# A change to a kernel

A Trainium2 kernel in raw Bass. Each change is traced through the code before it is run; then its result is given, and at the end why.

## The inputs

From the reference program:

~~~python
D_MODEL = 1024
BATCH = 1
SEQ = 256
DEPTH = 1
HG_HEADS = 4
HG_KDIM = 128
HG_VDIM = 128
HG_WIDTH = HG_HEADS * HG_KDIM
CHUNK = 32
LRU_WIDTH = 512
LRU_BLOCKS = 8
LRU_BLOCK_DIM = LRU_WIDTH // LRU_BLOCKS
CONV_WIDTH = 4
LRU_C = 8.0
D_MIX = HG_WIDTH + LRU_WIDTH
D_IN = 4 * HG_WIDTH + 2 * LRU_WIDTH
D_FF = -(-8 * D_MODEL // (3 * 256)) * 256
EPS = 1e-6
D_MIX_2 = D_MODEL
HEAD_DIM = 64
RET_WIDTH = D_MIX_2 // 2
SB_WIDTH = D_MIX_2 - RET_WIDTH
N_RET_HEADS = RET_WIDTH // HEAD_DIM
N_SB_HEADS = SB_WIDTH // HEAD_DIM
RET_CHUNK = 128
SB_BLOCK = 128
ROPE_BASE = 10000.0
IN_COLS = 4 * RET_WIDTH + 3 * SB_WIDTH
N_KEYS = 128
N_EXPERTS = N_KEYS * N_KEYS
PEER_HEADS = 8
PEER_TOPK = 16
PEER_QDIM = 256
PEER_HALF = PEER_QDIM // 2
PEER_BLOCK = 128
_drawn_inputs = setup_inputs
def setup_inputs(seed=0):
    out = dict(first_inputs(seed))
    for name, value in second_inputs(seed + 1).items():
        if name != "x":
            out[name + "_2"] = value
    return out
def setup_inputs(seed=0):
    import zlib
    import numpy as np
    out = dict(_drawn_inputs(seed))
    spreads = {}
    factors = {'hg_norm_w': 3.828,
     'lru_ba': 38.463,
     'lru_bx': 24.39,
     'sb_q_gain_2': 2.954,
     'sb_k_gain_2': 2.955,
     'ffn_norm_w': 3.146}
    for name, (base, spread) in spreads.items():
        noise = np.random.default_rng([zlib.crc32(name.encode()), seed]).standard_normal(out[name].shape)
        drawn = base * np.exp(spread * noise) if base else spread * noise
        out[name] = __import__('jax').numpy.asarray(drawn.astype(out[name].dtype))
    for name, factor in factors.items():
        out[name] = (out[name] * factor).astype(out[name].dtype)
    return out
~~~

## The kernel

This version passes the check below. Parts that the changes do not touch are left out, as marked.

~~~python
import math
from contextlib import ExitStack
import numpy as np
import concourse.bass as bass
from concourse import mybir
ALU = mybir.AluOpType
ACT = mybir.ActivationFunctionType
F32 = mybir.dt.float32
F32R = mybir.dt.float32r
U32 = mybir.dt.uint32
I32 = mybir.dt.int32
AX_X = mybir.AxisListType.X
T = 256
D = 1024
KD = D // 128
# ... lines 16 to 75 left out
    def up(self, name):
        self.n += 1
        assert self.value.setdefault(name, self.n) == self.n, name
        return self.sem, 1
    def at(self, name):
        return self.sem, self.value.get(name, 1)
# ... lines 82 to 100 left out
def build(nc, xT, vecs, cst, decay, pos, w_in, w_out, w_gu, w_down, ada, w_in2, w_out2, w_q, w_iv, w_sv, w_rv, subk, lru_w,
          peer, out):
    ctx = ExitStack()
    with ctx:
# ... lines 105 to 114 left out
        arena = sb("arena", 14 * 1024)
# ... lines 116 to 123 left out
        xn = sb("xn", 2048)
# ... lines 125 to 129 left out
        rstd = sb("rstd", 512)
# ... lines 131 to 137 left out
        def blk(i, n=1024):
            return arena[:, i * 1024:i * 1024 + n]
        def v3(ap, m):
            return ap.rearrange("p (n m) -> p n m", m=m)
# ... lines 142 to 151 left out
        hk = lambda k: one_(hT, k)
        xk = lambda k: one_(xn, k)
# ... lines 154 to 158 left out
        MUL, ADD, SUB, MAX, MIN = ALU.mult, ALU.add, ALU.subtract, ALU.max, ALU.min
# ... lines 160 to 166 left out
        PN, AN, VN = (Steps(sem(n)) for n in ("s_pe_norm", "s_act_norm", "s_dve_norm"))
# ... lines 168 to 178 left out
        ALL = [HI, LOV, USED, XHI, XLO, GHI, GLO, PN, AN, VN, PH, AH, VH, PL, AL, VL, PG, AG, VG, PM, AM, VM, PS, AS, VS,
               PR, AR, VR, PQ, AQ, VQ, VT, VTI, AE, VD, AD, PU, VO]
        units, place, nth, before, last, groups = [], [], [], [], {}, []
# ... lines 182 to 228 left out
        at = len(units) + len(units) % 2
# ... lines 230 to 265 left out
        g1s, g2s = small[:, 112:120], small[:, 120:128]
        sf, ff, kk, lf, bb, eb, kdec, qs, qdec, vtok, kstT, scT = (blk(i) for i in range(12))
        Sst = arena[:, 12 * 1024:14 * 1024]
        lx, xc, lg, gs = xn[:, 0:1024], xn[:, 1024:2048], bb, qs
        la_, th_, a_, ig_ = kk, lx, ff, lf
        gx = sq[:, 1024:2048]
        posi = arena[:, 13 * 1024:13 * 1024 + T].bitcast(I32)
        accm, acct, x1s = arena[:, 2 * 1024:8 * 1024], blk(9, 3 * 1024), blk(6, 2048)
        sgm = [arena[:, i * T:(i + 1) * T] for i in range(4)]
        sub = [subk_sb[:, 0:1024], subk_sb[:, 1024:2048]]
        r1, r2 = one_(rstd, 0), one_(rstd, 1)
        rq2, rk2, sbq, sbk, rv, sv, rgs = (blk(i) for i in range(7))
        scR = [arena[:, 7 * 1024 + i * 384:7 * 1024 + (i + 1) * 384] for i in range(4)]
        w9 = 9 * 1024 - 512
        az, be, st = ([arena[:, w9 + (4 * a + i) * 384:w9 + (4 * a + i + 1) * 384] for i in range(4)] for a in range(3))
        raw, tmp, yr, ys = sq[:, 0:1024], sq[:, 1024:2048], xn[:, 0:1024], xn[:, 1024:2048]
        SC = [blk(0, 2048), blk(2, 2048)]
        h2t, x2t, g2b = [blk(4), blk(5)], sq[:, 0:1024], subk_sb[:, 0:1024]
        pk = arena[:, 8 * 1024:11 * 1024]
        dgr = [arena[:, 11 * 1024 + i * 128:11 * 1024 + (i + 1) * 128] for i in range(8)]
        gated_out = blk(2)
        xg = [arena[:, 2 * 1024 + 129 * k:2 * 1024 + 129 * (k + 1)] for k in range(KD)]
# ... lines 288 to 297 left out
        rows_at = [ring_sb[:, p * 2048:(p + 1) * 2048] for p in range(SLOTS // 2)] + [blk(6, 2048), xn[:, :]]
# ... lines 299 to 331 left out
        def pe(e):
# ... lines 333 to 354 left out
            def gemm(us, name, until, mid=None, fresh=None):
                b = bank(until)
                where[name] = b
                if fresh is not None:
                    for u in us:
                        e.wait_ge(*HI.at(u))
                    for k in range(KD):
                        for i, u in enumerate(us):
# ... lines 363 to 366 left out
                            mm = e.matmul(o, lo_w(u)[:, kc(k)], hi_of(k), start=False, stop=k == KD - 1, skip_group_check=True)
                            if k == KD - 1:
                                mm.then_inc(*USED.up(u))
                    return
                for i, u in enumerate(us):
                    o = one_(pb[b], i)
                    e.wait_ge(*HI.at(u))
                    for k in range(KD):
                        product(o, u, kc(k), k, hi_of, lo_of, k == 0, False)
                    e.wait_ge(*rest_of(u))
                    for k in range(KD - 1):
                        e.matmul(o, lo_w(u)[:, kc(k)], hi_of(k), start=False, stop=False)
                    e.matmul(o, lo_w(u)[:, kc(KD - 1)], hi_of(KD - 1), start=False, stop=True).then_inc(*USED.up(u))
                    if i == 0 and mid is not None:
                        mid()
            def gemm_tok(us4, name, until, mid=None):
                bs = [bank((until[0], (until[1], tile))) for tile in range(2)]
                where[name] = bs
                for i, u in enumerate(us4):
# ... lines 386 to 389 left out
                    for kk_ in range(2):
                        k, cols = 2 * i + kk_, slice(kk_ * 512, (kk_ + 1) * 512)
                        for tile in range(2):
# ... lines 393 to 395 left out
                            mm = e.matmul(o, hi_of(k)[:, tok], lo_w(u)[:, cols], start=False, stop=k == KD - 1)
                    mm.then_inc(*USED.up(u))
            def sums(name, keep, until):
# ... lines 399 to 401 left out
                e.wait_ge(*VN.at((name, "part", 6)))
# ... lines 403 to 406 left out
            def plain_sums():
                b = where["x1"] = bank((AN, "x1ln"))
                e.wait_ge(*VN.at(("x1", "part", 2)))
# ... lines 410 to 519 left out
            residual(U_wo, "wo", VN, hg_norm)
# ... lines 521 to 529 left out
            for i in range(4):
                bank((VN, ("dn", 2 * i + 1)), 4 + i)
# ... lines 532 to 686 left out
            def out_half(tile, i, ks, o):
                for j, u in enumerate(U_wo2[2 * i:2 * i + 2]):
                    if tile == 0 and ks[0] == 4:
                        e.wait_ge(*landed(u))
                    for k in ks:
                        if tile == 0 and i == 0 and j == 0:
                            e.wait_ge(*(VS.at(("o", k // 2 - 2)) if k >= 4 else VR.at(("yg", k))))
                        mm = e.matmul(o[:, j * 128:(j + 1) * 128], slot(u)[:, kc(k)], xk(k)[:, tile * 128:(tile + 1) * 128],
# ... lines 695 to 703 left out
            for i in range(4):
                bank((VN, ("wo2", 2 * i + 1, 0)), outs[i])
# ... lines 706 to 710 left out
            def first_query(ks):
                for k in ks:
                    e.wait_ge(*VN.at(("n3", "xg", k)))
                    for j in range(2):
                        if k == 0:
                            e.wait_ge(*landed(U_wq[j]))
                        mm = e.matmul(pb[where["qry", 0, 0]][:, j * 129:(j + 1) * 129], slot(U_wq[j])[:, kc(k)], xg[k],
                                      start=k == 0 and j == 0, stop=k == KD - 1, skip_group_check=True)
                if ks[-1] == KD - 1:
# ... lines 720 to 722 left out
            b = where["n3", 0] = bank((AN, ("n3", "ln", 0)))
            e.wait_ge(*VN.at(("n3", "part", 6)))
            e.matmul(pb[b][:, 0:128], c_("ones"), sq[:, 0:128], start=True, stop=False)
            e.wait_ge(*AN.at(("n3", "sq", 7)))
            e.matmul(pb[b][:, 0:128], c_("ones"), one_(sq, sq_slot(7))[:, 0:128], start=False, stop=True).then_inc(*PN.up(("n3", 0)))
            first_query(range(4, 8))
            b = where["rtok"] = bank((AN, "rtok"))
            e.wait_ge(*AN.at(("n3", "rstd", 0)))
            e.matmul(pb[b][:, 0:1], rstd[:, 0:128], c_("ident")[:, 0:1], start=True, stop=True).then_inc(*PN.up("rtok"))
# ... lines 732 to 734 left out
            def query_tile(h, tile):
                b = where["qry", h, tile] = bank((AQ, ("qry", h, tile)))
                for k in range(KD):
                    e.wait_ge(*AN.at(("n3", "full", k, tile)))
                    for j in range(2):
# ... lines 740 to 742 left out
                        mm = e.matmul(pb[b][:, j * 128:(j + 1) * 128], slot(u)[:, kc(k)], xk(k)[:, tile * 128:(tile + 1) * 128],
                                      start=k == 0 and j == 0, stop=k == KD - 1, skip_group_check=True)
                        if k == KD - 1 and tile == 1:
                            mm.then_inc(*USED.up(u))
                        elif k == KD - 1 and j == 1:
                            mm.then_inc(*PQ.up(("qry", h)))
            def query_half(h, j):
# ... lines 750 to 753 left out
                for k in range(KD):
                    mm = e.matmul(one_(pb[where["qry", h]], j), slot(u)[:, kc(k)], xk(k), start=k == 0, stop=k == KD - 1)
# ... lines 756 to 804 left out
            turned(xk, 0, ("h2t", 0))
# ... lines 806 to 809 left out
            def second_sums():
                b = where["n3", 1] = bank((AN, ("n3", "ln", 1)))
                e.wait_ge(*AN.at(("n3", "squares")))
                for k in range(KD):
                    mm = e.matmul(pb[b][:, 0:128], c_("ones"), one_(sq, k)[:, 128:256], start=k == 0, stop=k == KD - 1)
                mm.then_inc(*PN.up(("n3", 1)))
            for i in range(NB + 1):
# ... lines 817 to 833 left out
                if i == 10:
                    turned(xk, 1, ("h2t", 1))
                if i == 13:
                    gate_rows()
                if i in (28, 60):
                    turned(hk, i // 32, ("x2t", i // 32))
        def act(e):
# ... lines 841 to 850 left out
            def square(name, k):
                if k == 7:
                    e.wait_ge(*VN.at((name, "part", 1)))
                e.activation(one_(sq, sq_slot(k)), hk(k), ACT.Square,
# ... lines 855 to 859 left out
            def inv_root(name):
                e.wait_ge(*AN.at((name, "ln")))
                e.activation(one_(rstd, 0), one_(stdt, 0), ACT.Exp, scale=-0.5).then_inc(*AN.up((name, "rstd")))
            def x_hi(name, shift=None):
                for k in range(KD):
                    e.wait_ge(*VN.at((name, "xn", k)))
                    if shift is None:
                        e.activation(hi_of(k), xk(k), ACT.Copy).then_inc(*XHI.up((name, k)))
                    else:
                        e.activation(hi_of(k), xk(k), ACT.Identity, bias=shift(k)).then_inc(*XHI.up((name, k)))
# ... lines 870 to 872 left out
            def residual(us8, name, between):
# ... lines 874 to 878 left out
                for i in range(4):
# ... lines 880 to 882 left out
                    for j in range(2):
                        e.wait_ge(*VN.at((name, 2 * i + j)))
                        square({"wo": "n1", "wo2": "n3"}[name], 2 * i + j)
# ... lines 886 to 890 left out
            for k in range(KD):
# ... lines 892 to 987 left out
            def hg_norm():
                for hp in range(2):
# ... lines 990 to 994 left out
                    e.activation(half(rstd, 0), half(stdt, 0), ACT.Exp, scale=-0.5).then_inc(*AH.up(("hr", hp)))
# ... lines 996 to 1026 left out
            for i in range(4):
                for n in (2 * i, 2 * i + 1):
                    e.wait_ge(*VN.at(("dn", n)))
# ... lines 1030 to 1032 left out
            e.activation(r2, one_(stdt, 0), ACT.Exp, scale=-0.5).then_inc(*AN.up(("n2", "rstd")))
# ... lines 1034 to 1082 left out
            for i in range(2):
                e.wait_ge(*USED.at(U_sk[2 * i + 1]))
                e.activation(half(sbk, i), pb[where["sk", i]][:, :], ACT.Copy).then_inc(*AS.up(("sk", i)))
                group_rms(("k", i), ("q", i), (half(sbk, i), ("sk", i)), lambda: take1((U_sk[2:4], U_sv[0:2])[i]))
            take(U_sv[2:4])
            e.wait_ge(*USED.at(U_dn[NF - 1]))
            for i in range(2):
                e.dma_start(sub[i], subk[:, i * 1024:(i + 1) * 1024]).then_inc(s_sub, 16)
            e.wait_ge(*USED.at(U_sv[3]))
            for tile in range(2):
                e.activation(half(sv, tile), pb[where["sv"][tile]][:, :], ACT.Copy).then_inc(*AS.up(("sv", tile)))
            sb_pair(0)
            take(U_rq[0:2])
            for i in range(2):
                e.activation(x1s[:, i * 1024:(i + 1) * 1024], hT[:, i * 1024:(i + 1) * 1024], ACT.Square).then_inc(*AN.up(("x1", "sq", i)))
            copy_raw("rq", U_rq, 0)
            sb_pair(2)
            take(U_rq[2:4])
            copy_raw("rq", U_rq, 1)
            sb_pair(4)
            take(U_rk[0:2])
            copy_raw("rk", U_rk, 0)
            sb_pair(6)
            take(U_rk[2:4])
            copy_raw("rk", U_rk, 1)
            e.wait_ge(*PN.at("x1"))
            e.activation(one_(stdt, 0), pb[where["x1"]][:, 0:T], ACT.Ln, scale=1.0 / D, bias=c_("eps")).then_inc(*AN.up("x1ln"))
            e.wait_ge(*AN.at("x1ln"))
            e.activation(r1, one_(stdt, 0), ACT.Exp, scale=-0.5).then_inc(*AN.up("r1"))
            sb_pair(8)
            take(U_rv[0:2])
            take(U_rv[2:4])
            e.wait_ge(*USED.at(U_rv[3]))
            for tile in range(2):
                e.activation(half(rv, tile), pb[where["rv"][tile]][:, :], ACT.Copy).then_inc(*AR.up(("rv", tile)))
            def sb_norm(i):
                e.wait_ge(*PS.at(("out", 4 * i + 3)))
                e.activation(half(ys, i), pb[6 + i][:, :], ACT.Copy).then_inc(*AS.up(("ys", i)))
                group_rms(("o", i), ("k", i), (half(ys, i), ("ys", i)))
            def ret_mean(i):
                e.wait_ge(*PR.at(("out", 4 * i + 3)))
                e.activation(half(yr, i), pb[4 + i][:, :], ACT.Copy).then_inc(*AR.up(("yr", i)))
            sb_norm(0)
            take(U_rg[0:2])
            sb_norm(1)
            e.wait_ge(*USED.at(U_rg[1]))
            e.activation(half(rgs, 0), pb[where["rg", 0]][:, :], ACT.Copy).then_inc(*AR.up(("rg", 0)))
            ret_mean(0)
            ret_mean(1)
            take(U_rg[2:4])
            for i in range(2):
                e.wait_ge(*VR.at(("yc", i)))
                e.wait_ge(*VS.at(("o", i)))
                e.activation(half(tmp, i), half(yr, i), ACT.Square).then_inc(*AR.up(("yn", "sq", i)))
            for i in range(2):
                e.wait_ge(*PR.at(("yn", i)))
                e.activation(half(tmp, i), pb[where["yn", i]][:, :], ACT.Ln, bias=c_("eps")).then_inc(*AR.up(("yn", "ln", i)))
                e.wait_ge(*AR.at(("yn", "ln", i)))
                e.activation(half(tmp, i), half(tmp, i), ACT.Exp, scale=-0.5).then_inc(*AR.up(("yn", "r", i)))
            e.preload_act_table_set(SIGM)
            e.wait_ge(*VR.at(("rk", "out", 0)))
            e.activation(half(raw, 0), half(rgs, 0), ACT.Sigmoid).then_inc(*AR.up(("rgs", 0)))
            e.wait_ge(*USED.at(U_rg[3]))
            e.wait_ge(*VR.at(("rk", "out", 1)))
            e.activation(half(raw, 1), pb[where["rg", 1]][:, :], ACT.Sigmoid).then_inc(*AR.up(("rgs", 1)))
            e.preload_act_table_set(LNEXP)
            def n3_root(tile):
                cols = slice(tile * 128, (tile + 1) * 128)
                e.wait_ge(*PN.at(("n3", tile)))
                e.activation(stdt[:, cols], pb[where["n3", tile]][:, 0:128], ACT.Ln, scale=1.0 / D, bias=c_("eps")).then_inc(*AN.up(("n3", "ln", tile)))
                e.wait_ge(*AN.at(("n3", "ln", tile)))
                if tile == 0:
                    e.activation(rstd[:, 256:384], stdt[:, cols], ACT.Exp, scale=0.5).then_inc(*AN.up("std"))
                e.activation(rstd[:, cols], stdt[:, cols], ACT.Exp, scale=-0.5).then_inc(*AN.up(("n3", "rstd", tile)))
            for k in range(KD):
                if k == 7:
                    e.wait_ge(*VN.at(("n3", "part", 1)))
                e.wait_ge(*VN.at(("wo2", k, 0)))
                e.activation(one_(sq, sq_slot(k))[:, 0:128], hk(k)[:, 0:128], ACT.Square).then_inc(*AN.up(("n3", "sq", k)))
            n3_root(0)
# ... lines 1163 to 1169 stand in the diff
                for n in ns:
                    e.wait_ge(*USED.at(U_wo2[n // 4 * 4 + 3]))
                    e.activation(gated_out[:, n * 128:(n + 1) * 128], pb[6 + n // 4][:, (n % 4) * 128:(n % 4 + 1) * 128], ACT.Copy,
                                 scale=mod[:, 16 + n:17 + n]).then_inc(*AN.up(("t1gate", n)))
            def second_squares():
                e.wait_ge(*VN.at("t1"))
                e.activation(v3(sq[:, :], T)[:, :, 128:256], v3(hT[:, :], T)[:, :, 128:256], ACT.Square).then_inc(*AN.up(("n3", "squares")))
            def query_tile(h, tile):
                e.wait_ge(*(USED.at(U_wq[2 * h + 1]) if tile else PQ.at(("qry", h))))
                if h == 2:
                    e.wait_ge(*PQ.at(("SC", 4) if tile else ("SC", 0, 0)))
                e.activation(v3(qry[h % 2], T)[:, :, tile * 128:(tile + 1) * 128], v3(pb[where["qry", h, tile]][:, 0:256], 128),
                             ACT.Copy).then_inc(*AQ.up(("qry", h, tile)))
            def query(h):
                e.wait_ge(*USED.at(U_wq[2 * h + 1]))
                if h == 4:
                    e.wait_ge(*PQ.at(("SC", 2, 0)))
                    e.wait_ge(*PQ.at(("SC", 0, 1)))
                else:
                    e.wait_ge(*PQ.at({3: ("SC", 1, 1), 5: ("SC", 3), 6: ("SC", 2, 1), 7: ("SC", 5)}[h]))
                e.activation(qry[h % 2], pb[where["qry", h]][:, :], ACT.Copy).then_inc(*AQ.up(("qry", h)))
            def scores(h, tiles):
                name = (h,) if len(tiles) == 2 else (h, tiles[0])
                e.wait_ge(*PQ.at(("SC",) + name))
                for i, tile in enumerate(tiles):
                    a = e.activation(SC[tile][:, h * 256:(h + 1) * 256], pb[where[("SC",) + name]][:, i * 256:(i + 1) * 256], ACT.Copy)
                a.then_inc(*AQ.up(("SC",) + name))
            def turned(dst, name):
                for g in range(2):
                    e.wait_ge(*PQ.at((name, g)))
                    e.activation(dst[:, g * 512:(g + 1) * 512], pb[where[name, g]][:, :], ACT.Copy).then_inc(*AQ.up((name, g)))
            def choose(n):
                e.wait_ge(*VT.at((n, "nb")))
                if n == 0:
                    e.wait_ge(*AN.at("rtok"))
                e.activation(ex[:, n * 16:(n + 1) * 16], bsv, ACT.Exp, bias=nb, scale=1.0 if n else rtok,
                             accum_out=ssum).then_inc(*AE.up(n))
            def prepare(i):
                e.wait_ge(*VD.at(("dot", GR[i][-1])))
                cols = slice(GR[i].start, GR[i].stop)
                e.activation(ae[:, cols], aa[:, cols], ACT.Gelu).then_inc(*AD.up(("gelu", i)))
                e.wait_ge(*VD.at(("act", i)))
                for col in GR[i]:
                    if col >= 8:
                        e.wait_ge(*PU.at(("row", col - 8)))
                    e.activation(dgr[col % 8], c_("ident"), ACT.Copy, scale=ae[:, col:col + 1]).then_inc(*AD.up(("dg", col)))
            def finish(tile):
                for g in range(2):
                    gsl = slice(g * 512, (g + 1) * 512)
                    e.wait_ge(*VO.at((tile, "x", g)))
                    e.dma_start(out[tile * 128:(tile + 1) * 128, gsl], x2t[:, gsl]).then_inc(s_out, 16)
            shifted(0)
            e.wait_ge(*PN.at("rtok"))
            e.activation(rtok, pb[where["rtok"]][:, 0:1], ACT.Copy).then_inc(*AN.up("rtok"))
            query_tile(1, 0)
            scores(1, (0,))
            turned(h2t[0], ("h2t", 0))
            choose(0)
            second_gate(range(4))
            for i in range(NB + 1):
                if i == 2:
                    n3_root(1)
                if i < NB:
                    prepare(i)
                if i == 0:
                    second_gate(range(4, 8))
                if i == 1:
                    choose(1)
                    query_tile(2, 0)
                    second_squares()
                if i == 2:
                    scores(2, (0,))
                    shifted(1)
                if i - 3 in second_at:
                    scores(second_at[i - 3], (1,))
                if i - 3 in query_at and query_at[i - 3][1]:
                    scores(query_at[i - 3][0], (0, 1))
                if i - 1 in second_at:
                    query_tile(second_at[i - 1], 1)
                if i - 1 in query_at and query_at[i - 1][1]:
# ... lines 1250 to 1266 left out
        def dve(e):
# ... lines 1268 to 1275 left out
            def part(name, k):
                e.wait_ge(*AN.at((name, "sq", k)))
                if k in (0, KD - 1):
                    return
                if k > 1:
                    e.wait_ge(*VN.at((name, "part", k - 1)))
                a1, o = one_(sq, 0), one_(sq, sq_slot(k))
                e.tensor_tensor(a1, a1, o, ADD).then_inc(*VN.up((name, "part", k)))
            def normed(name, scale, rs, shift=None):
                def low(k):
                    e.wait_ge(*XHI.at((name, k)))
                    if shift is None:
                        e.tensor_tensor(lo_of(k), xk(k), hi_of(k).bitcast(F32), SUB).then_inc(*XLO.up((name, k)))
                    else:
                        e.scalar_tensor_tensor(out=lo_of(k), in0=xk(k), scalar=shift(k), in1=hi_of(k).bitcast(F32), op0=ADD,
                                               op1=SUB).then_inc(*XLO.up((name, k)))
                e.wait_ge(*AN.at((name, "rstd")))
                for k in range(KD):
                    e.scalar_tensor_tensor(out=xk(k), in0=hk(k), scalar=scale(k), in1=rs, op0=MUL, op1=MUL).then_inc(*VN.up((name, "xn", k)))
                    if k:
                        low(k - 1)
                low(KD - 1)
            def residual(us8, name, between, gate=None):
                us = [us8[2 * i:2 * i + 2] for i in range(4)]
                nm = {"wo": "n1", "wo2": "n3"}[name]
# ... lines 1301 to 1304 left out
                for i in range(4):
# ... lines 1306 to 1309 left out
                    for j in range(2):
                        k = 2 * i + j
                        o = one_(pb[where[name, i]], j)
                        if gate is None:
                            e.tensor_tensor(hk(k), hk(k), o, ADD).then_inc(*VN.up((name, k)))
                        else:
                            e.scalar_tensor_tensor(out=hk(k), in0=o, scalar=gate(k), in1=hk(k), op0=MUL, op1=ADD).then_inc(*VN.up((name, k)))
# ... lines 1317 to 1320 left out
            for k in range(KD - 1):
# ... lines 1322 to 1325 left out
            normed("n0", lambda k: vc("mix", k), one_(rstd, 0))
# ... lines 1327 to 1392 left out
            bl = v3(bb, CH)[:, :, CH - 1:CH].broadcast_to([128, 32, CH])
            e.tensor_tensor(v3(sf, CH), bl, v3(bb, CH), SUB).then_inc(*VH.up("d"))
# ... lines 1395 to 1411 left out
            hgm = c_("hgm").bitcast(U32).unsqueeze(1).broadcast_to([128, 4, 128])
            for tile in range(2):
                e.wait_ge(*PH.at(("sc", tile)))
                e.copy_predicated(v3(half(scT, tile), 128), hgm, v3(pb[6 + tile][:, :], 128)).then_inc(*VH.up(("sc", tile)))
# ... lines 1416 to 1423 left out
                    e.tensor_copy(Sof(1), pb[b][:, :]).then_inc(*VH.up(("S", 1)))
# ... lines 1425 to 1476 left out
            def hg_norm():
                for hp in range(2):
                    e.wait_ge(*AH.at(("hr", hp)))
                    e.scalar_tensor_tensor(out=half(eb, hp), in0=pb[6 + hp][:, :], scalar=vc("hgn"), in1=half(rstd, 0), op0=MUL,
# ... lines 1481 to 1487 left out
            normed("n1", lambda k: vc("ffn", k), one_(rstd, 0))
# ... lines 1489 to 1518 left out
            def sums_of_32(half_):
                e.wait_ge(*VM.at(("turned", half_)))
                e.tensor_reduce(red[:, 96 * half_:96 * half_ + 96], v3(acct, 32), AX_X, ADD).then_inc(*VM.up(("red", half_)))
# ... lines 1522 to 1555 left out
            for i in range(4):
                e.wait_ge(*(PG.at(("dn", i)) if i < 3 else USED.at(U_dn[NF - 1])))
                for n_ in (2 * i, 2 * i + 1):
                    e.tensor_tensor(hk(n_), hk(n_), one_(pb[4 + i], n_ % 2), ADD).then_inc(*VN.up(("dn", n_)))
# ... lines 1560 to 1565 left out
            def scale_x1():
                e.wait_ge(*AN.at("r1"))
                for k in range(KD):
                    e.scalar_tensor_tensor(out=hk(k), in0=hk(k), scalar=vc("fin", k), in1=r1, op0=MUL, op1=MUL).then_inc(*VN.up(("x1", k)))
            cb = cosT[:, :].unsqueeze(1).broadcast_to([128, 2, T])
            sb_ = sinT[:, :].unsqueeze(1).broadcast_to([128, 2, T])
            sbm = c_("sbm").unsqueeze(1).broadcast_to([128, 2, 128])
# ... lines 1573 to 1606 left out
            def rope_turn(name, dst, i):
                e.wait_ge(*AR.at((name, "raw", i)))
                e.tensor_tensor(v3(half(dst, i), T), v3(half(raw, i), T), cb, MUL).then_inc(*VR.up((name, "cos", i)))
                e.wait_ge(*VR.at((name, "cos", i)))
                e.wait_ge(*PR.at((name, "rot", i)))
                e.tensor_tensor(v3(half(raw, i), T), v3(pb[where[name, "rot", i]][:, :], T), sb_, MUL).then_inc(*VR.up((name, "sin", i)))
# ... lines 1613 to 1628 left out
            group_rms(("k", 0), vc("sbk"), half(sbk, 0))
            sums_of_32(1)
            take1(U_sv[0:2])
            group_rms(("k", 1), vc("sbk"), half(sbk, 1))
            take(U_sv[2:4])
            take_sums(1)
            e.scalar_tensor_tensor(out=g2s, in0=mod[:, 32:40], scalar=1.0, in1=vc("n2", 0, 8), op0=ADD, op1=MUL).then_inc(*VM.up("g2s"))
            sb_pair(0)
            take(U_rq[0:2])
            sb_pair(2)
            take(U_rq[2:4])
            rope_turn("rq", rq2, 0)
            for i, n_ in enumerate((1024, 512, 256)):
                e.wait_ge(*(VN.at(("x1", "part", i - 1)) if i else AN.at(("x1", "sq", 1))))
                e.tensor_tensor(x1s[:, 0:n_], x1s[:, 0:n_], x1s[:, n_:2 * n_], ADD).then_inc(*VN.up(("x1", "part", i)))
            sb_pair(4)
            take(U_rk[0:2])
            rope_turn("rq", rq2, 1)
            sb_pair(6)
            take(U_rk[2:4])
            rope_turn("rk", rk2, 0)
            sb_pair(8)
            take(U_rv[0:2])
            rope_turn("rk", rk2, 1)
            take(U_rv[2:4])
            scale_x1()
            def ret_scores(h):
                p, w = pb[where["rs", h]], scR[h % 4]
                dec = slot(U_dec[h // 4])[:, (h % 4) * T:(h % 4 + 1) * T]
                e.wait_ge(*PR.at(("rs", h)))
                if h % 4 == 0:
                    e.wait_ge(*landed(U_dec[h // 4]))
                if h >= 4:
                    e.wait_ge(*PR.at(("out", h - 4)))
                e.tensor_tensor(w[:, 0:T], p[:, 0:T], dec, MUL)
                e.tensor_tensor(w[:, T:T + 128], p[:, T:T + 128], dec[:, 0:128], MUL).then_inc(*VR.up(("sc", h)))
            def ret_mean(i):
                e.wait_ge(*PR.at(("ym", i)))
                e.tensor_tensor(half(yr, i), half(yr, i), pb[where["ym", i]][:, :], SUB).then_inc(*VR.up(("yc", i)))
            for h in range(4):
                ret_scores(h)
                if h == 2:
                    group_rms(("o", 0), vc("sbo"), half(ys, 0))
            take(U_rg[0:2])
            group_rms(("o", 1), vc("sbo"), half(ys, 1))
            for h in range(4, 8):
                ret_scores(h)
                if h == 5:
                    ret_mean(0)
            ret_mean(1)
            take(U_rg[2:4])
            for i in range(2):
                e.wait_ge(*AR.at(("yn", "r", i)))
                for k in (2 * i, 2 * i + 1):
                    e.scalar_tensor_tensor(out=one_(yr, k), in0=one_(yr, k), scalar=vc("retg", k), in1=one_(tmp, k), op0=MUL,
                                           op1=MUL).then_inc(*VR.up(("yn", k)))
            e.wait_ge(*AR.at(("rgs", 0)))
            e.tensor_tensor(half(rgs, 0), half(rgs, 0), half(raw, 0), MUL).then_inc(*VR.up(("rg", 0)))
            e.wait_ge(*USED.at(U_rg[3]))
            e.wait_ge(*AR.at(("rgs", 1)))
            e.tensor_tensor(half(rgs, 1), pb[where["rg", 1]][:, :], half(raw, 1), MUL).then_inc(*VR.up(("rg", 1)))
            for k in range(4):
                e.wait_ge(*VR.at(("yn", k)))
                e.wait_ge(*VR.at(("rg", k // 2)))
                e.tensor_tensor(one_(yr, k), one_(yr, k), one_(rgs, k), MUL).then_inc(*VR.up(("yg", k)))
            e.wait_ge(*VM.at("g2s"))
            for k in range(KD):
                e.wait_ge(*VN.at(("x1", k)))
            def n3_part(k):
                e.wait_ge(*AN.at(("n3", "sq", k)))
                if k:
                    if k > 1:
                        e.wait_ge(*VN.at(("n3", "part", k - 1)))
                    e.tensor_tensor(sq[:, 0:128], sq[:, 0:128], one_(sq, sq_slot(k))[:, 0:128], ADD).then_inc(*VN.up(("n3", "part", k)))
            e.tensor_copy(arena[:, 2 * 1024 + 128:2 * 1024 + 8 * 129:129], mod[:, 24:32]).then_inc(*VN.up(("n3", "shift")))
            for n in range(KD):
                e.wait_ge(*PR.at(("wo2", n // 2)))
                e.scalar_tensor_tensor(out=hk(n)[:, 0:128], in0=pb[where["wo2"][n // 2]][:, (n % 2) * 128:(n % 2 + 1) * 128],
                                       scalar=mod[:, 16 + n:17 + n], in1=hk(n)[:, 0:128], op0=MUL, op1=ADD).then_inc(*VN.up(("wo2", n, 0)))
                if n:
# ... lines 1709 to 1724 stand in the diff
                e.tensor_tensor(h1, h1, v3(gated_out, 128), ADD).then_inc(*VN.up("t1"))
# ... lines 1726 to 1732 stand in the diff
                e.max_index(idx[:, 0:8], vals[:, 0:8], src).then_inc(*VT.up((*name, "index")))
                e.match_replace(tmp_, vals[:, 0:8], src, NEG).then_inc(*VT.up((*name, "rest")))
                e.wait_ge(*VT.at((*name, "rest")))
                e.max(vals[:, 8:16], tmp_).then_inc(*VT.up((*name, "max2")))
                e.wait_ge(*VT.at((*name, "max2")))
                e.max_index(idx[:, 8:16], vals[:, 8:16], tmp_).then_inc(*VT.up((*name, "index2")))
            def best_of_list(n, p):
                tile, h = n // 8, n % 8
                if p == 0:
                    if n == 0:
                        e.wait_ge(*PQ.at(("SC", 0, 0)))
                    elif tile == 0:
                        e.wait_ge(*AQ.at(("SC", h) if h >= 3 else ("SC", h, 0)))
                    if n:
                        e.wait_ge(*VT.at((n - 1, "gates")))
                        e.wait_ge(*VTI.at(n - 1))
                s = SC[tile][:, (2 * h + p) * 128:(2 * h + p + 1) * 128] if n else pb[where["SC", h, 0]][:, p * 128:(p + 1) * 128]
                if p:
                    e.wait_ge(*VT.at((n, 0, "index2")))
                top16(s, sc2[:, 0:128], tsv[:, p * 16:p * 16 + 16], tiu[:, p * 16:p * 16 + 16], n, p)
            def pair_up(n):
                e.wait_ge(*VT.at((n, 1, "index2")))
                e.tensor_copy(tif, tiu[:, :]).then_inc(*VT.up((n, "tif")))
                e.tensor_tensor(v3(cand, 16), tsv[:, 0:16].unsqueeze(2).broadcast_to([128, 16, 16]),
                                tsv[:, 16:32].unsqueeze(1).broadcast_to([128, 16, 16]), ADD).then_inc(*VT.up((n, "cand")))
            def best_of_pairs(n):
                e.wait_ge(*VT.at((n, "cand")))
                e.wait_ge(*AE.at(n - 1))
                top16(cand, cand2, bsv, bcu[:, :], n, "best")
                e.wait_ge(*VT.at((n, "best", "index2")))
                e.tensor_scalar(nb, bsv[:, 0:1], -1.0, None, MUL).then_inc(*VT.up((n, "nb")))
            def experts(n):
                best_of_list(n, 0)
                best_of_list(n, 1)
                pair_up(n)
                if n:
                    best_of_pairs(n)
                    decode(n, 0, 16)
                    return
                e.wait_ge(*VT.at((n, "cand")))
                e.max(bsv[:, 0:8], cand).then_inc(*VT.up((n, "best", "max")))
                e.wait_ge(*VT.at((n, "best", "max")))
                e.max_index(bcu[:, 0:8], bsv[:, 0:8], cand).then_inc(*VT.up((n, "best", "index")))
                e.wait_ge(*VT.at((n, "best", "index")))
                decode(n, 0, 8)
                e.match_replace(cand2, bsv[:, 0:8], cand, NEG).then_inc(*VT.up((n, "best", "rest")))
                e.wait_ge(*VT.at((n, "best", "rest")))
                e.max(bsv[:, 8:16], cand2).then_inc(*VT.up((n, "best", "max2")))
                e.wait_ge(*VT.at((n, "best", "max2")))
                e.max_index(bcu[:, 8:16], bsv[:, 8:16], cand2).then_inc(*VT.up((n, "best", "index2")))
                e.wait_ge(*VT.at((n, "best", "index2")))
                e.wait_ge(*AN.at("rtok"))
                e.tensor_scalar(nb, bsv[:, 0:1], rtok, -1.0, MUL, MUL).then_inc(*VT.up((n, "nb")))
                decode(n, 8, 16)
            def decode(n, a, b):
                m = b - a
                part_, two = slice(a, b), lambda ap: ap.rearrange("p (a s) -> p a s", a=2)[:, :, a:b]
                e4 = eq[:, 0:32 * m].rearrange("p (a s m) -> p a s m", a=2, m=16)
                e.tensor_scalar(abu[:, a:b], bcu[:, part_], 4, None, ALU.logical_shift_right).then_inc(*VT.up((n, a, "row")))
                e.tensor_scalar(abu[:, 16 + a:16 + b], bcu[:, part_], 15, None, ALU.bitwise_and).then_inc(*VT.up((n, a, "col")))
                e.wait_ge(*VT.at((n, a, "col")))
                e.tensor_copy(two(abf), two(abu[:, :])).then_inc(*VT.up((n, a, "abf")))
                e.wait_ge(*VT.at((n, a, "abf")))
                e.tensor_tensor(e4, c_("iota").unsqueeze(1).unsqueeze(1).broadcast_to([128, 2, m, 16]),
                                two(abf).unsqueeze(3).broadcast_to([128, 2, m, 16]), ALU.is_equal).then_inc(*VT.up((n, a, "eq")))
                e.wait_ge(*VT.at((n, a, "eq")))
                e.tensor_tensor(e4, e4, tif.rearrange("p (a m) -> p a m", a=2).unsqueeze(2).broadcast_to([128, 2, m, 16]),
                                MUL).then_inc(*VT.up((n, a, "pick")))
                e.wait_ge(*VT.at((n, a, "pick")))
                e.tensor_reduce(two(iab), e4, AX_X, ADD).then_inc(*VT.up((n, a, "iab")))
                e.wait_ge(*VT.at((n, a, "iab")))
                e.scalar_tensor_tensor(out=idsb[:, n * 16 + a:n * 16 + b], in0=iab[:, a:b], scalar=128.0, in1=iab[:, 16 + a:16 + b],
                                       op0=MUL, op1=ADD).then_inc(*VTI.up(n if b == 16 else "half"))
            def gates(n):
                e.wait_ge(*AE.at(n))
                e.reciprocal(ssum, ssum).then_inc(*VT.up((n, "inv")))
                e.wait_ge(*VT.at((n, "inv")))
                e.tensor_scalar(gts[:, n * 16:(n + 1) * 16], ex[:, n * 16:(n + 1) * 16], ssum, None, MUL).then_inc(*VT.up((n, "gates")))
            def choose(n):
                experts(n)
# ... lines 1813 to 1860 left out
            for i in range(2, NB + 1):
# ... lines 1862 to 1865 left out
                if i == 11:
                    e.wait_ge(*PN.at(("n3", 1)))
                    for k in range(KD):
# ... lines 1869 to 1871 left out
        def pool(e):
            through = (VN.at(("wo2", 0, 0)),)
# ... lines 1874 to 1965 left out
~~~

## The check

Each version is built for the chip and then run in the instruction-level simulator with its race detector on. The run must end, and the outputs must be finite and agree with the reference within bounds. A version can fail by a data race, a semaphore race, a deadlock, NaN or inf, wrong values, a read of memory that it has not written, or a refusal by the build. The simulator fills memory that was never written with NaN and refuses most reads of bytes that still belong to an earlier tile. The race detector takes semaphore waits and drains, with what follows from them, as order. Queue order serves between TensorE's matmuls and transposes, except in the row-tile case below; on another engine it does not order a compute instruction's write after an earlier compute instruction's read, whatever the distance. It also counts as data races, when nothing orders them, two engines on one PSUM bank and 32-partition quadrant, reads included; two matmuls from different row tiles of one tiling mode into one bank and quadrant; and two Pool instructions in which different Q7 cores both read or both write the same 16 partitions, the cores being counted from each operand's start partition. A wait on an engine's compute instruction covers its earlier compute instructions. Most reads of SBUF or PSUM bytes last written under another tensor's name are refused, padding included.

## Change 1, to the kernel above

~~~diff
--- before.py
+++ after.py
@@ -1163,7 +1163,7 @@
             def shifted(tile):
                 cols = slice(tile * 128, (tile + 1) * 128)
                 for k in range(KD):
-                    e.wait_ge(*VN.at(("n3", "xn", 0 if tile else k, tile)))
+                    e.wait_ge(*VN.at(("n3", "xn", tile)))
                     e.activation(xk(k)[:, cols], xk(k)[:, cols], ACT.Identity, bias=mod[:, 24 + k:25 + k],
                                  scale=g2s[:, k:k + 1] if tile else 1.0).then_inc(*AN.up(("n3", "full", k, tile)))
             def second_gate(ns):
@@ -1709,16 +1709,15 @@
                     n3_part(n - 1)
                 e.wait_ge(*VN.at(("wo2", n, 0)))
                 e.tensor_scalar(xg[n][:, 0:128], hk(n)[:, 0:128], g2s[:, n:n + 1], None, MUL).then_inc(*VN.up(("n3", "xg", n)))
+            e.wait_ge(*AN.at(("n3", "rstd", 0)))
+            e.tensor_tensor(v3(xn[:, :], T)[:, :, 0:128], v3(arena[:, 2 * 1024:2 * 1024 + 8 * 129], 129)[:, :, 0:128],
+                            rstd[:, 0:128].unsqueeze(1).broadcast_to([128, 8, 128]), MUL).then_inc(*VN.up(("n3", "xn", 0)))
             e.wait_ge(*AN.at("std"))
             e.wait_ge(*PQ.at(("qry", 0)))
             for j in range(2):
                 q = pb[where["qry", 0, 0]][:, j * 129:(j + 1) * 129]
                 e.scalar_tensor_tensor(out=qry[0][:, j * T:j * T + 128], in0=rstd[:, 256:384], scalar=q[:, 128:129], in1=q[:, 0:128],
                                        op0=MUL, op1=ADD).then_inc(*VQ.up(("qry", 0, 0) if j else ("qry", 0, 0, "first")))
-            e.wait_ge(*AN.at(("n3", "rstd", 0)))
-            for k in range(KD):
-                e.scalar_tensor_tensor(out=xk(k)[:, 0:128], in0=hk(k)[:, 0:128], scalar=g2s[:, k:k + 1], in1=rstd[:, 0:128],
-                                       op0=MUL, op1=MUL).then_inc(*VN.up(("n3", "xn", k, 0)))
             def second_add():
                 e.wait_ge(*AN.at(("t1gate", 7)))
                 h1 = v3(hT[:, :], T)[:, :, 128:256]
@@ -1726,7 +1725,7 @@
             def second_norm():
                 e.wait_ge(*AN.at(("n3", "rstd", 1)))
                 e.tensor_tensor(v3(xn[:, :], T)[:, :, 128:256], v3(hT[:, :], T)[:, :, 128:256],
-                                rstd[:, 128:256].unsqueeze(1).broadcast_to([128, 8, 128]), MUL).then_inc(*VN.up(("n3", "xn", 0, 1)))
+                                rstd[:, 128:256].unsqueeze(1).broadcast_to([128, 8, 128]), MUL).then_inc(*VN.up(("n3", "xn", 1)))
             def top16(src, tmp_, vals, idx, *name):
                 e.max(vals[:, 0:8], src).then_inc(*VT.up((*name, "max")))
                 e.wait_ge(*VT.at((*name, "max")))
~~~

### Trace

1. Hunks in order.
 - ACT `shifted`: the wait name changes from `("n3", "xn", 0 if tile else k, tile)` to `("n3", "xn", tile)`.
 - DVE main: eight `scalar_tensor_tensor` writes of `xk(k)[:, 0:128]` from `hk`, `g2s` and `rstd` are removed. One `tensor_tensor` over [128, 8, 128] is added, reading `xg` in the arena and `rstd`, writing `xn`, and placed ahead of the `("qry", 0)` wait. It makes one VN increment instead of eight.
 - DVE `second_norm`: its increment is renamed `("n3", "xn", 1)`.

2. Names. `Steps.up` asserts one value per name. The new names are `("n3","xn",0)` and `("n3","xn",1)`. The three-part names in `normed` start with "n0" or "n1" where printed, so nothing collides. `shifted(0)` waits for the single instruction that writes all eight blocks, and `shifted(1)` for the one in `second_norm`. Both waits match their producers.

3. Shape and values. `xg[k]` is `arena[:, 2048+129k : 2048+129(k+1)]`. The view `v3(arena[:, 2048:3080], 129)[:, :, 0:128]` gives offset 2048 for k=0, 2564 for k=4 and 2951 for k=7, ending at 3078. Column 128 of each block (the shift) is skipped. `xn` blocks are 256 apart, with columns 0:128 taken. The value is hk·g2s·rstd, the same product as before with another rounding order. Both inputs are F32 in SBUF over all partitions, and the second is a stride-0 broadcast, which `second_norm` also uses. The operands are legal.

4. Does the earlier write of `xn[.., 0:128]` overtake its readers? `out_half` for tile 0 reads those columns on PE. The DVE loop waits `PR.at(("wo2", n // 2))` for n=0..7, so all four output pairs are complete. Besides, the `rstd` wait follows a later PE matmul, and TensorE matmuls complete in order. Closed by those waits.

5. Does anything overwrite `xg` while the new instruction reads it? `gated_out = blk(2)` is arena 2048..3071, written by ACT in `second_gate`. ACT runs `shifted(0)` first, whose wait on `("n3","xn",0)` is met only when the new instruction is done. That write-after-read is ordered.

6. Is every `xg` block ordered before the new read on the same engine? The loop runs, for each n: write `hk(n)`, `n3_part(n-1)`, wait `VN.at(("wo2", n, 0))`, write `xg[n]` with `VN.up(("n3","xg",n))`.
 - First trip, n=0: `("wo2",0,0)`, then xg 0.
 - Middle trip, n=4: `("wo2",4,0)`, part 3, xg 4.
 - Last trip, n=7: `("wo2",7,0)`, part 6, the wait on `("wo2",7,0)`, then xg 7.
 The next lines are `e.wait_ge(*AN.at(("n3", "rstd", 0)))` and the `tensor_tensor`. No VN wait on `("n3","xg",7)` stands between.

7. Could the `rstd` wait imply it? AN rstd 0 follows AN `ln 0`, which follows `PN.at(("n3", 0))`. On PE that matmul follows `VN.at(("n3","part",6))` and `AN.at(("n3","sq",7))`. Part 6 comes after xg 6 and before xg 7, so xg 0..6 are covered. `sq 7` follows `VN.at(("wo2",7,0))`, which is also before xg 7. PE waits for xg 7 in `first_query(range(4, 8))`, printed after the `PN.up(("n3", 0))` matmul, so that wait is not in the chain. The lines just before `b = where["n3", 0]` are left out; the printed half covers k=4..7, so the earlier call has no printed reason to wait for xg 7.

8. What did the old order supply? `e.wait_ge(*PQ.at(("qry", 0)))` follows PE reads of xg 7, and now stands after the new instruction. The removed code read `hk`, covered by the loop's `("wo2", n, 0)` waits, and never `xg`.

9. Does DVE queue order serve? The Trainium skill's VectorE page says the pipeline DRAIN does not make a same-engine read-after-write safe without a semaphore, with stale tails measured. The check counts only waits and explicit drains on this engine. The AN wait comes from ACT and carries no knowledge of xg 7. So `arena[2951:3079]` is written by one DVE instruction and read by the next with nothing between them.

10. The rest: the `qry` instructions keep their `std` and `("qry", 0)` waits and do not touch `xn`. No wait was lost for them, and no cycle appears, since `rstd 0` does not depend on the new instruction.

11. Weighing: names, shapes, values and write-after-read orders hold. The unordered read of `xg[7]` after its write is present on every schedule, because it lies in the dependency graph. The forecast is a data race on the arena bytes of `xg[7]` between the last `tensor_scalar` and the new `tensor_tensor`.

Verdict before the run: it fails with a data race (chance of passing: 6 in 100).

### Result

The version failed with a data race.

~~~text
RaceCondition: Single-core race (core 0)
READ(arena) without proper synchronization with prior op WRITE(arena) which is DVE instruction #597, but this READ is only synchronized with DVE instructions through #596.
Prior Instruction I-4565 : DVE TensorScalarPtr wait:S[s_dve_norm]>=90 out=[dt.float32@arena_set+2951:[[14336, 128], [1, 128]]] in=[dt.float32@hT_set+1792:[[2048, 128], [1, 128]], dt.float32@small_set+127:[[256, 128], [1, 1]]] op0=AluOpType.mult reverse0=False op1=AluOpType.bypass reverse1=False apply_transpose=False is_tensor_scalar_addr=False is_scalar_tensor_tensor=False is_tensor_tensor_scan=False negate_second_output=False  update:S[s_dve_norm]++1
Current Instruction I-4567 : DVE TensorTensor wait:S[s_act_norm]>=45 out=[dt.float32@xn_set:[[2048, 128], [256, 8], [1, 128]]] in=[dt.float32@arena_set+2048:[[14336, 128], [129, 8], [1, 128]], dt.float32@rstd_set:[[512, 128], [0, 8], [1, 128]]] op=AluOpType.mult  update:S[s_dve_norm]++1
~~~

## Trying a fix

Step 6 found this fault. DVE instruction #597 is the last `tensor_scalar`, writing `xg[7]` at arena offset 2951; the new `tensor_tensor` reads from 2048 in blocks of 129 and is ordered only through #596. A wait on `VN.at(("n3", "xg", KD - 1))` before it has to be supplied.

~~~diff
--- before.py
+++ after.py
@@ -1710,4 +1710,5 @@
                 e.wait_ge(*VN.at(("wo2", n, 0)))
                 e.tensor_scalar(xg[n][:, 0:128], hk(n)[:, 0:128], g2s[:, n:n + 1], None, MUL).then_inc(*VN.up(("n3", "xg", n)))
+            e.wait_ge(*VN.at(("n3", "xg", KD - 1)))
             e.wait_ge(*AN.at(("n3", "rstd", 0)))
             e.tensor_tensor(v3(xn[:, :], T)[:, :, 0:128], v3(arena[:, 2 * 1024:2 * 1024 + 8 * 129], 129)[:, :, 0:128],
~~~

The wait names the increment of the `xg[7]` write itself, and a wait on an engine's compute instruction covers its earlier compute instructions, so all eight blocks are ordered before the read. The producer precedes the wait in the DVE queue, so no cycle arises. The remaining risk is a second fault the first one hid: a left-out reader that leaned on the old eight increments or on the `("qry", 0)` wait standing earlier, or an overwrite of `xg` bytes. Chance of passing: 87 in 100.

The patched version passed the check.

The pass confirms that the missing order on the `xg[7]` write was the only fault the check found; the patched version was not run on a chip. The patch cures it: the wait names that write's own increment, so all eight blocks are ordered. It gives up no part of the change, only any overlap of the new instruction with the end of that write.

## Why change 1 failed

The rule is the check's: on DVE, queue order is not order, and only a wait or a drain, with what follows from it, orders a read after a write. The Trainium skill's VectorE page supports it: a same-engine read after write with no semaphore was measured stale on trn2, in the last ≈32 bf16 columns of the written tile. Here the read reaches `xg[7]` only after seven other blocks, so whether a chip would read stale data at this distance is unclear and not run.

Before the change these lines read `hk`, which the loop's own `("wo2", n, 0)` waits cover.

The trace in hindsight. Step 6 decided it by placing the write of `xg[7]` next to the read with no VN wait between, and step 7 by following the `rstd` chain to its end at part 6.

Step 7 leaned on left-out lines when it said the earlier `first_query` call has "no printed reason to wait for xg 7"; the message settles that doubt. Step 3's "another rounding order" does not hold: the removed `scalar_tensor_tensor` also multiplied `hk` by `g2s` first and by `rstd` second, in F32, as `xg` and the new instruction do. That does not bear on the verdict, and the patched version's outputs agreed with the reference within bounds.

To carry over. When a DVE instruction is changed to read a buffer that earlier DVE instructions fill in a loop, check that a wait or a drain covers the last trip's write; a wait on another engine covers only what its chain of waits reaches.
